# A change to a kernel

A Trainium2 kernel in raw Bass. Each change is traced through the code before it is run; then its result is given, and at the end why.

## The inputs

From the reference program:

~~~python
D_MODEL = 1024
BATCH = 1
SEQ = 512
DEPTH = 1
DEC_BATCH = 8
DEC_SEQ = 4
PAST_LEN = 4096
PAGE_SIZE = 128
HEAD_DIM = 64
Q_BLOCK = 128
NSA_HEADS = 8
NSA_KV_GROUPS = 2
NSA_HPG = NSA_HEADS // NSA_KV_GROUPS
CMP_LEN = 32
CMP_STRIDE = 16
CMP_HIDDEN = 2 * HEAD_DIM
SLC_LEN = 64
SLC_TOPN = 16
SLC_Q_BLOCK = 64
NSA_WIN = 512
FORCE_BONUS = 1.0e4
RWKV_HEADS = 8
RWKV_W = RWKV_HEADS * HEAD_DIM
R_DECAY = 64
R_ICLR = 64
R_GATE = 128
SHIFT_W = 3 * RWKV_W + R_DECAY + R_ICLR + R_GATE
GN_EPS = 64e-5
DIL_CONFIGS = ((128, 1), (512, 4), (2048, 16))
DIL_HPG = 4
DIL_HEADS = DIL_HPG * len(DIL_CONFIGS)
DIL_W = DIL_HEADS * HEAD_DIM
FF_HIDDEN = -(-8 * D_MODEL // (3 * 256)) * 256
NSA_Q = NSA_HEADS * HEAD_DIM
NSA_KV = 2 * NSA_KV_GROUPS * HEAD_DIM
NSA_GATE = 3 * NSA_HEADS
IN_SPLITS = (NSA_Q, NSA_KV, NSA_KV, NSA_KV, NSA_GATE, SHIFT_W, DIL_W, DIL_W, DIL_W, 3 * D_MODEL)
IN_W = sum(IN_SPLITS)
DEEPNORM_ALPHA = (2 * DEPTH) ** 0.25
DEEPNORM_BETA = (8 * DEPTH) ** -0.25
~~~

The reference program's inputs, by name, type and shape:

~~~text
x_prompt: float32 [1, 512, 1024]
x_sample: float32 [8, 4, 1024]
cache_nsa_cmp: float32 [1, 320, 2, 2, 128, 64]
cache_nsa_slc: float32 [1, 320, 2, 2, 128, 64]
cache_nsa_win: float32 [1, 8, 2, 2, 512, 64]
state_rwkv: float32 [1, 8, 8, 64, 64]
state_rwkv_shift: float32 [1, 8, 1, 1792]
cache_dil0: float32 [1, 8, 2, 4, 128, 64]
cache_dil1: float32 [1, 8, 2, 4, 512, 64]
cache_dil2: float32 [1, 8, 2, 4, 2048, 64]
page_table: int32 [8, 32]
c_prompt: float32 [1, 1024]
c_sample: float32 [8, 1024]
w_ada: float32 [1, 1024, 6144]
b_ada: float32 [1, 6144]
w_in: float32 [1, 1024, 8472]
phi_w1: float32 [1, 2, 32, 64, 128]
phi_pe: float32 [1, 2, 32, 64]
phi_w2: float32 [1, 2, 128, 64]
rw_mu: float32 [1, 1792]
rw_w0: float32 [1, 512]
rw_w2: float32 [1, 64, 512]
rw_a0: float32 [1, 512]
rw_a2: float32 [1, 64, 512]
rw_g2: float32 [1, 128, 512]
rw_kk: float32 [1, 512]
rw_ka: float32 [1, 512]
rw_rk: float32 [1, 8, 64]
rw_gn_g: float32 [1, 512]
rw_gn_b: float32 [1, 512]
w_br_a: float32 [1, 512, 1024]
w_br_b: float32 [1, 512, 1024]
w_br_c: float32 [1, 256, 1024]
w_o: float32 [1, 1024, 1024]
ln1_g: float32 [1, 1024]
ln1_b: float32 [1, 1024]
ln2_g: float32 [1, 1024]
ln2_b: float32 [1, 1024]
w_ffn1: float32 [1, 1024, 5632]
w_ffn2: float32 [1, 2816, 1024]
~~~

## The kernel

This version passes the check below. Parts that the changes do not touch are left out, as marked.

~~~python
import math
from contextlib import ExitStack
import numpy as np
import concourse.bass as bass
from concourse import mybir
P = 128
D = 1024
KD = D // P
SEQ = 512
DB, DT = 8, 4
NS = DB * DT
NT = SEQ + NS
HN = NT // 2
# ... lines 14 to 20 left out
FF = 2816
ALPHA = 2.0 ** 0.25
GN_EPS = 64e-5
LN_EPS = 1e-5
# ... lines 25 to 43 left out
TILES = {}
# ... lines 45 to 58 left out
PROW = {}
_r = 0
for _n, _c in PROWS:
    PROW[_n] = _r
# ... lines 63 to 66 left out
class Chain:
    def __init__(self, eng, sem):
        self.eng, self.sem, self.n = eng, sem, 0
    def __call__(self, ins):
        ins.then_inc(self.sem, 1)
        self.n += 1
        self.eng.wait_ge(self.sem, self.n)
# ... lines 74 to 83 left out
def sb_maker(nc, ctx, phase):
    return lambda name, shape, dt=F32: ctx.enter_context(nc.sbuf_tensor(f"{phase}_{name}", shape, dt))
def ps_maker(nc, ctx, phase):
    return lambda name, shape: ctx.enter_context(nc.psum_tensor(f"{phase}_{name}", shape, F32))
def conditioning(nc, a, m):
    with ExitStack() as ctx:
        sem, sb, ps = (f(nc, ctx, "ada") for f in (sem_maker, sb_maker, ps_maker))
        xtok = sb("xtok", [P, 5, D])
        hT = sb("hT", [P, KD, NT])
        xT = sb("xT", [P, KD, NT])
# ... lines 94 to 102 left out
        loaded = sem("loaded")
# ... lines 104 to 106 left out
        vch, modulated, high, saved = sem("vch"), sem("modulated"), sem("high"), sem("saved")
# ... lines 108 to 132 left out
            def _(act):
                act.wait_ge(loaded, NLOAD)
                nc.scalar.activation(c9[:, :], c9[:, :], ACT.Silu).then_inc(silu, 1)
                act.wait_ge(modulated, 1)
                for k in range(KD):
                    nc.scalar.activation(m["hh"][:, k], hT[:, k], ACT.Copy).then_inc(high, 1)
# ... lines 139 to 165 left out
                dve.tensor_copy(m["prm"][:, :], psc[:, 0:NPROW]).then_inc(cev, 1)
# ... lines 167 to 178 left out
                chain(dve.tensor_scalar(m["modT"][:, KD:2 * KD, :], m["modT"][:, KD:2 * KD, :], 1.0, None, ALU.add))
# ... lines 180 to 199 left out
        r = dve.tensor_tensor(m["modT"][:, t0 + 4 * j:t0 + 4 * j + 4, :],
                              turned.rearrange("p (i j c) -> p j i c", i=4, j=4)[:, j, :, 0:1 + DB],
                              m["prm"][:, PROW["b_ada"] + t0 + 4 * j:PROW["b_ada"] + t0 + 4 * j + 4]
                              .unsqueeze(2).to_broadcast([P, 4, 1 + DB]), ALU.add)
# ... lines 204 to 213 left out
def split_high(eng, hi, x):
    return eng.tensor_copy(hi, x)
def split_low(eng, lo, x, hi):
    return eng.tensor_tensor(lo, x, hi.bitcast(F32), ALU.subtract)
def split_product(pe, out, w, x, first, last):
    parts = ((w[0], x[0]), (w[0], x[1]), (w[1], x[0]))
    for n, (l, r) in enumerate(parts):
        for h in range(2):
            i = pe.matmul(out[:, h, 0:HN], l, r[:, h * HN:(h + 1) * HN], start=(first and n == 0), stop=(last and n == 2))
    return i
# ... lines 224 to 226 left out
        first = min(heads, key=lambda x: (x[0], x[1]))
# ... lines 228 to 240 left out
        sem, sb, ps = (f(nc, ctx, "inp") for f in (sem_maker, sb_maker, ps_maker))
# ... lines 242 to 244 left out
        of = lambda name: [n for n, x in enumerate(self.tiles) if 0 <= x[1] - TILE0[name] < TILES[name]]
        self.shift, self.gates = of("pb"), of("ga")
# ... lines 247 to 250 left out
        self.wh, self.wl = sb("wh", [P, 2, KD, P], F32R), sb("wl", [P, 2, KD, P], F32R)
# ... lines 252 to 255 left out
        self.acc = ps("acc", [P, 2, 512])
        self.tb = ps("tb", [P, 512])
        self.loaded = [sem(f"w{i}") for i in range(self.NW)]
        self.high, self.low, self.done, self.evac, self.turned, self.kept, self.sig = (
            sem(s) for s in ("high", "low", "done", "evac", "turned", "kept", "sig"))
        self.stored = [sem(f"st{i}") for i in range(3)]
# ... lines 262 to 264 left out
        self.ch = sem("ch")
    def at(self, n, k=0.0):
# ... lines 267 to 282 left out
        for n, (c, t, rows) in enumerate(self.tiles):
# ... lines 284 to 317 left out
        ident, acc, o = self.m["ident"], self.acc, self.o
# ... lines 319 to 335 left out
        for n, (c, t, rows) in enumerate(self.tiles):
# ... lines 337 to 390 left out
        for n, (c, t, rows) in enumerate(self.tiles):
# ... lines 392 to 406 left out
    def vector(self, dve):
        for n, (c, t, rows) in enumerate(self.tiles):
            yield self.at(n - 1, -0.4) if n else self.at(0) - 0.9
            dve.wait_ge(self.high, n + 1)
            split_low(dve, self.wl[:, n % 2, :, 0:rows], self.w[:, n % self.NW, :, 0:rows], self.wh[:, n % 2, :, 0:rows]).then_inc(self.low, 1)
# ... lines 412 to 418 left out
    for g, (win, _) in enumerate(DIL):
# ... lines 420 to 425 left out
        rows = TM[SEQ + b * DT:SEQ + (b + 1) * DT]
# ... lines 427 to 432 left out
        for g, (win, _) in enumerate(DIL):
# ... lines 434 to 442 left out
    for name, w, heads, rows, cut in (("dil2", 2048, 8, 1, 28), ("dil1", 512, 8, 4, 4), ("win", 512, 4, 4, 4), ("dil0", 128, 8, 16, 1)):
        src = a["cache_nsa_win" if name == "win" else f"cache_{name}"][0].rearrange("b v h t d -> (b v h) (t d)")
        dst = a[f"o_{name}_s"][0].rearrange("b v h t d -> (b v h) (t d)")
# ... lines 446 to 451 left out
    first, last = 15, len(proj.tiles) - 2
    for i, (dst, src) in enumerate(pieces):
# ... lines 454 to 457 left out
def head_sums(pe, out, ones, x, ready=None):
# ... lines 459 to 461 left out
def halves(ap):
    return ap.rearrange("p (h c) -> p h c", h=2)
# ... lines 464 to 472 left out
class Mixer:
    def __init__(self, nc, a, m, ctx, proj):
        sem, sb, ps = (f(nc, ctx, "rw") for f in (sem_maker, sb_maker, ps_maker))
# ... lines 476 to 478 left out
        self.omka, self.eps = sb("omka", [P, 4]), sb("eps", [P, 1])
# ... lines 480 to 482 left out
        self.ld, self.av, self.tmp, self.cum = (sb(n, [P, 4, P]) for n in ("ld", "av", "tmp", "cum"))
# ... lines 484 to 493 left out
        self.S = sb("S", [P, 4, HD])
        self.X1, self.U = sb("X1", [P, 512]), sb("U", [P, 512])
        self.sq = sb("sq", [P, 4, P])
        flat = lambda x: x.rearrange("p h c -> p (h c)")
# ... lines 498 to 502 left out
        self.B, self.C, self.D = ps("B", [P, 2, 512]), ps("C", [P, 2, 512]), ps("D", [P, 512])
        self.uses = 0
        self.pach, self.sach, self.nach = (sem(n) for n in ("pach", "sach", "nach"))
        self.consts, self.sht, self.ch, self.free = (sem(n) for n in ("consts", "sht", "ch", "free"))
        self.pbl, self.mixed, self.squashed, self.lora, self.lorad, self.squares, self.summed, self.rooted = (
            sem(n) for n in ("pbl", "mixed", "squashed", "lora", "lorad", "squares", "summed", "rooted"))
        self.bonused, self.bsum, self.cumd, self.exps, self.final, self.turned, self.tkept = (
            sem(n) for n in ("bonused", "bsum", "cumd", "exps", "final", "turned", "tkept"))
# ... lines 511 to 513 left out
        self.s0, self.x1, self.x1k, self.osp, self.ok, self.u, self.uk, self.sd, self.sk, self.od, self.oadd, self.cch = (
            sem(n) for n in ("s0", "x1", "x1k", "osp", "ok", "u", "uk", "sd", "sk", "od", "oadd", "cch"))
        self.mean, self.cen, self.var, self.std, self.gated, self.normed, self.nch, self.back, self.fin, self.fink = (
            sem(n) for n in ("mean", "cen", "var", "std", "gated", "normed", "nch", "back", "fin", "fink"))
    at = staticmethod(lambda h: (slice((h % 2) * 64, (h % 2) * 64 + 64), h // 2))
    pos = staticmethod(lambda h: (h % 2) * 4 + h // 2)
    def rows(self, name):
        return self.m["prm"][:, PROW[name]:PROW[name] + 4]
# ... lines 522 to 573 left out
        m, D, xm = self.m, self.D, self.xm
# ... lines 575 to 619 left out
        nc, D, m = self.nc, self.D, self.m
# ... lines 621 to 662 left out
        m, D, xm, pbt, tmp, kk, kp, bb = self.m, self.D, self.xm, self.pbt, self.tmp, self.kk, self.kp, self.bb
        prm = m["prm"]
# ... lines 665 to 737 left out
        pos, at = self.pos, self.at
# ... lines 739 to 800 left out
        split = lambda x: x.rearrange("p (a f) c -> p a f c", a=2)
# ... lines 802 to 837 left out
        pos, at, C, S = self.pos, self.at, self.C, self.S
# ... lines 839 to 907 left out
    def state_vector(self, dve):
        C, S = self.C, self.S
# ... lines 910 to 931 left out
        m, D, ones = self.m, self.D, self.m["headones"]
# ... lines 933 to 995 left out
    def __init__(self, nc, a, m, ot, sem, sb):
        self.a, self.out, self.ot = a, m["sample_state_out"], ot
        self.S = sb("sS", [P, self.HR, HD])
        self.tmp = sb("stmp", [P, self.HH, HD])[:, :, :]
        self.qs = sb("sq_", [P, DT, 6, HD])
        self.q = [self.qs[:, t] for t in range(DT)]
        self.vs = sb("vs", [P, DT, self.HR])
        self.sa = sb("sa", [P, self.HR])
        self.o = sb("o", [P, DT, self.HR])
        self.loaded, self.ch, self.done, self.back = (sem(s) for s in ("sloaded", "sch", "sdone", "sback"))
# ... lines 1006 to 1060 left out
        sem, sb = (f(nc, ctx, "rws") for f in (sem_maker, sb_maker))
# ... lines 1062 to 1066 left out
            def _(sp):
                weave(proj.sync(sp), mix.sync(sp))
                proj.finish(sp)
                sp.wait_ge(m["prompt_state_out"], 16)
            @block.tensor
            def _(pe):
                weave(proj.tensor(pe), mix.prepare_tensor(pe), mix.chunk_tensor(pe), mix.state_tensor(pe), mix.norm_tensor(pe))
            @block.scalar
            def _(act):
                weave(proj.scalar(act), mix.prepare_scalar(act), mix.chunk_scalar(act), mix.state_scalar(act), mix.norm_scalar(act))
            @block.vector
            def _(dve):
                weave(proj.vector(dve), mix.prepare_vector(dve), mix.chunk_vector(dve), mix.state_vector(dve), mix.norm_vector(dve),
                      mix.sample.vector(dve, PROLOGUE + 2, 10))
            @block.gpsimd
            def _(pool):
                weave(mix.pool(pool), shift_caches(pool, proj, a, m["copied"]))
class Compression:
# ... lines 1085 to 1087 left out
        sem, sb, ps = (f(nc, ctx, "cmp") for f in (sem_maker, sb_maker, ps_maker))
        self.nc, self.a, self.m = nc, a, m
        self.work = [(s, c) for s in range(DB - 1) for c in range(4)] + [(s, c) for c in range(4) for s in (DB, DB - 1)]
        self.steps = [w for w, (s, c) in enumerate(self.work) if s < DB]
        self.nhalf = lambda s: 2 if s < DB else 1
        self.rows = lambda s: P if s < DB else SEQ // 16
# ... lines 1094 to 1104 left out
        first = sb("R", [P, 4, 2, 1024])
# ... lines 1106 to 1114 left out
        self.pT = ps("pT", [P, 4, 512])
# ... lines 1116 to 1232 left out
    def scalar(self, act):
        nc = self.nc
        def high(w):
            if w >= 2:
                act.wait_ge(self.hd, w - 1)
            for k, at, x in self.keep_at(w):
                act.wait_ge(self.turned, k + 1)
                nc.scalar.activation(self.RTh[at], x, ACT.Copy).then_inc(self.high, 1)
# ... lines 1241 to 1243 left out
        for w in range(len(self.steps)):
# ... lines 1245 to 1254 left out
            nc.scalar.activation(self.hid[:, w % 2, 0:nw], self.pH[:, w % 2, 0:nw], ACT.Gelu_apprx_tanh,
                                 bias=self.hc[:, c // 2:c // 2 + 1]).then_inc(self.act, 1)
    def vector(self, dve):
        m, pt = self.m, self.pt
        ch = Chain(dve, self.ix)
# ... lines 1260 to 1280 left out
        def low(k, at, x):
            dve.wait_ge(self.high, k + 1)
            split_low(dve, self.RTl[at], x, self.RTh[at]).then_inc(self.kept, 1)
# ... lines 1284 to 1313 left out
class Dilated:
    NK = 129
    PIECE = 43
    NB = 3
    def __init__(self, nc, a, m, ctx, cmp):
# ... lines 1319 to 1341 left out
    def load(self, eng, i):
        g, v, p = self.order[i]
        a, done = self.a, self.here[i % self.NB]
# ... lines 1345 to 1349 left out
        for h in range(4):
            if g > 0 and p == 2:
                eng.dma_start(buf[NS * h:NS * (h + 1), self.NK - 1 - n0, :], a["TM"][SEQ:NT, c + h * HD:c + (h + 1) * HD]).then_inc(done, 16)
            for t in range(DT):
                dst = buf[NS * h + t:NS * (h + 1):DT]
# ... lines 1355 to 1363 left out
    def sync(self, sp):
# ... lines 1365 to 1379 left out
        last = len(self.order) - self.NB + 1
# ... lines 1381 to 1397 left out
    def tensor(self, pe):
        m, cmp = self.m, self.cmp
        yield -2
        pe.wait_ge(self.fl, 16)
        pe.wait_ge(cmp.pek, 1)
        for n in range(6):
            i = pe.transpose((cmp.pH if n < 4 else cmp.pK)[0:NS, 1, (n % 4) * P:(n % 4 + 1) * P], self.qf[:, n, :], m["ident"][:, :])
        i.then_inc(self.qtr, 1)
        pe.wait_ge(self.qk, 2)
        yield 50
        pe.wait_ge(self.fin, 1)
        pe.wait_ge(cmp.ok, len(cmp.steps))
        pe.transpose(cmp.pK[0:HD, 0, 0:P], self.oo[:, :], m["ident"][:, :]).then_inc(self.ft, 1)
    def scalar(self, act):
        nc, s, st = self.nc, self.s, self.st
        for g in range(3):
            yield self.at(self.order.index((g, 0, 2)), 1.7)
            act.wait_ge(self.sx, g + 1)
            nc.scalar.activation(s[:, g, :], s[:, g, :], ACT.Exp, bias=st[:, 0, g:g + 1], accum_out=st[:, 1, g:g + 1]).then_inc(self.ex, 1)
        yield self.at(len(self.order), -0.2)
        act.wait_ge(self.sx, 4)
        nc.scalar.activation(st[:, 3, :], st[:, 0, :], ACT.Exp, scale=-1.0, bias=self.tot[:, 0:1]).then_inc(self.ex, 1)
        yield 50
        qA = prompt_tiles(self.m)["qA"]
        act.wait_ge(self.m["queries_in"], 32)
        nc.scalar.activation(qA, qA, ACT.Copy, scale=HD ** -0.5).then_inc(self.m["queries_scaled"], 1)
    def vector(self, dve):
# ... lines 1425 to 1432 left out
        for i, (g, v, p) in enumerate(self.order):
# ... lines 1434 to 1439 left out
            if v == 0:
# ... lines 1441 to 1443 left out
                dve.sem_inc(self.used, 1)
# ... lines 1445 to 1448 left out
            else:
# ... lines 1450 to 1453 left out
                dve.sem_inc(self.used, 1)
# ... lines 1455 to 1481 left out
def compress_and_dilate(nc, a, m):
    with ExitStack() as ctx:
        cmp = Compression(nc, a, m, ctx)
        dil = Dilated(nc, a, m, ctx, cmp)
        with nc.Block() as block:
            @block.sync
            def _(sp):
                cmp.sync(sp)
                dil.sync(sp)
            @block.gpsimd
            def _(pool):
                cmp.pool(pool)
            @block.tensor
            def _(pe):
                weave(cmp.tensor(pe), dil.tensor(pe))
            @block.scalar
            def _(act):
                weave(cmp.scalar(act), dil.scalar(act))
# ... lines 1500 to 1587 stand in the diff
    with ExitStack() as ctx:
        sem, sb, ps = (f(nc, ctx, "mrg") for f in (sem_maker, sb_maker, ps_maker))
        w = sb("w", [P, 3, NB, P])
        wh, wl = sb("wh", [P, 2, NB, P], F32R), sb("wl", [P, 2, NB, P], F32R)
        xh, xl = sb("xh", [P, NB, NT], F32R), sb("xl", [P, NB, NT], F32R)
        mh, ml = sb("mh", [P, KD, NT], F32R), sb("ml", [P, KD, NT], F32R)
        gt = sb("gt", [P, 6, NT])
        t1 = sb("t1", [P, NT])
        t2 = sb("t2", [P, NT])
        acc = ps("acc", [P, 4, 2, 512])
        xloaded, xhigh, xlow, whigh, wlow, sig, done, used, ch, out, oused, merged = (
# ... lines 1599 to 1604 stand in the diff
        with nc.Block() as block:
            @block.sync
            def _(sp):
                def load(i):
# ... lines 1609 to 1611 left out
                    if i >= KD:
                        sp.dma_start(w[:, i % 3, 0:KD, :], a["w_o"][0].rearrange("(k p) n -> p k n", p=P)[:, :, n * P:(n + 1) * P]).then_inc(loaded[i % 3], 16)
                        return
                    at = 0
                    for name, _, nk in BR:
                        sp.dma_start(w[:, i % 3, at:at + nk, :],
                                     a[name][0].rearrange("(k p) n -> p k n", p=P)[:, :, n * P:(n + 1) * P]).then_inc(loaded[i % 3], 16)
                        at += nk
                def gates(n):
                    if n >= 2:
                        sp.wait_ge(used, 3 * (n - 1))
# ... lines 1623 to 1625 left out
                for n in range(KD):
                    load(n)
                    gates(n)
                    if n == 2:
                        for k in range(KD):
# ... lines 1631 to 1636 stand in the diff
                    act.wait_ge(loaded[i % 3], arrived(i))
                    if i >= 2:
                        act.wait_ge(done if i < KD + 2 else out, 3 * (i - 1) if i < KD + 2 else i - KD - 1)
                    nc.scalar.activation(wh[:, i % 2, 0:chunks(i)], w[:, i % 3, 0:chunks(i)], ACT.Copy).then_inc(whigh, 1)
                at = 0
                for _, src, nk in BR:
                    nc.scalar.activation(xh[:, at:at + nk, :], m[src][:, :, :], ACT.Copy).then_inc(xhigh, 1)
                    at += nk
                    if at == 4:
                        weights(0)
                for n in range(KD):
                    act.wait_ge(gl[n % 2], 48 * (n // 2 + 1))
                    nc.scalar.activation(gt[:, 3 * (n % 2):3 * (n % 2) + 3, :], gt[:, 3 * (n % 2):3 * (n % 2) + 3, :], ACT.Sigmoid).then_inc(sig, 1)
# ... lines 1650 to 1655 stand in the diff
                    at = 0
                    pe.wait_ge(wlow, n + 1)
                    for b, (_, src, nk) in enumerate(BR):
                        u = 3 * n + b
                        if n == 0:
                            pe.wait_ge(xlow, b + 1)
                        if u >= 4:
                            pe.wait_ge(used, u - 3)
                        for k in range(nk):
                            i = split_product(pe, acc[:, u % 4], (wh[:, n % 2, at + k], wl[:, n % 2, at + k]),
                                              (xh[:, at + k], xl[:, at + k]), k == 0, k == nk - 1)
                        i.then_inc(done, 1)
                        at += nk
                for n in range(KD):
                    pe.wait_ge(wlow, KD + n + 1)
                    pe.wait_ge(used, 3 * KD)
                    if n >= 4:
                        pe.wait_ge(oused, n - 3)
                    for k in range(KD):
                        if n == 0:
# ... lines 1676 to 1681 stand in the diff
                def weights(i):
                    dve.wait_ge(whigh, i + 1)
                    split_low(dve, wl[:, i % 2, 0:chunks(i)], w[:, i % 3, 0:chunks(i)], wh[:, i % 2, 0:chunks(i)]).then_inc(wlow, 1)
                at = 0
                for b, (_, src, nk) in enumerate(BR):
                    dve.wait_ge(xhigh, b + 1)
                    split_low(dve, xl[:, at:at + nk, :], m[src][:, :, :], xh[:, at:at + nk, :]).then_inc(xlow, 1)
                    at += nk
                    if b == 0:
                        weights(0)
                for n in range(KD):
# ... lines 1693 to 1697 left out
                    dve.wait_ge(done, u + 1)
                    c(dve.tensor_tensor(halves(t1[:, :]), ac(u), g(0), ALU.mult))
                    dve.sem_inc(used, 1)
                    dve.wait_ge(done, u + 2)
                    c(dve.tensor_tensor(halves(t2[:, :]), ac(u + 1), g(1), ALU.mult))
                    dve.sem_inc(used, 1)
                    c(dve.tensor_tensor(t1[:, :], t1[:, :], t2[:, :], ALU.add))
                    dve.wait_ge(done, u + 3)
                    c(dve.tensor_tensor(halves(t2[:, :]), ac(u + 2), g(2), ALU.mult))
                    dve.sem_inc(used, 1)
                    c(dve.tensor_tensor(t1[:, :], t1[:, :], t2[:, :], ALU.add))
# ... lines 1709 to 1722 stand in the diff
    PIECES += [(n, 2, k0, min(KD, NF - k0)) for n in range(KD) for k0 in range(0, NF, KD)]
    PER_N = -(-NF // KD)
    N1 = 2 * NF
# ... lines 1726 to 1752 stand in the diff
                    elif i == N1:
                        pe.wait_ge(used, NF)
                    elif k0 == 0 and t >= 4:
# ... lines 1756 to 1816 stand in the diff
    units = [(qt, "A", h) for qt in range(4) for h in range(8)] + [(qt, "C", h) for qt in range(4) for h in range(4)]
    NU = len(units)
    mod_at = [4 + l for l in range(KD)] + [17 + l for l in range(KD)]
    turn_at = [mod_at[KD - 1] + 3, mod_at[2 * KD - 1] + 3]
    outs = [(31, 0, 4), (33, 4, 4), (35, 8, 4), (38, 12, 4), (46, 16, 4), (53, 20, 4)]
    with ExitStack() as ctx:
        sem, sb, ps = (f(nc, ctx, "pat") for f in (sem_maker, sb_maker, ps_maker))
# ... lines 1824 to 1828 left out
        pT = sb("pT", [P, 2, 3, SEQ])
# ... lines 1830 to 1838 left out
        qs, sc, sr, sx, sxt, ex, ee, tr, tk, pv, oe, ch = (
            sem(n) for n in ("qs", "sc", "sr", "sx", "sxt", "ex", "ee", "tr", "tk", "pv", "oe", "ch"))
        wl = [sem(f"wl{i}") for i in range(4)]
# ... lines 1842 to 1862 left out
        with nc.Block() as block:
            @block.sync
            def _(sp):
                for buf, name in ((qC, "qc"), (kC, "kc")):
                    t = TILE0[name] * P
                    sp.dma_start(buf[:, :, :], a["PT"][t:t + 768, 0:SEQ].rearrange("(n p) t -> p n t", p=P)).then_inc(loadedC, 16)
                c = TM_COL["vc"]
                sp.dma_start(vC[:, :, :], a["TM"][0:SEQ, c:c + 768].rearrange("(k p) c -> p k c", p=P)).then_inc(loadedC, 16)
                for l in range(2 * KD):
                    if l >= 4:
                        sp.wait_ge(mstep, l - 3)
                    t = (2 + 2 * (l // KD)) * KD * P
                    sp.dma_start(wada[:, l % 4, :], a["w_ada"][0, l % KD * P:(l % KD + 1) * P, t:t + ADA_W]).then_inc(wl[l % 4], 16)
                new_cache_rows(sp, a, m["token_rows_out"])
            @block.tensor
            def _(pe):
# ... lines 1879 to 1903 left out
                def out(n):
                    _, first, count = outs[n]
# ... lines 1906 to 1943 left out
            def _(act):
                for i in range(NU + 6):
# ... lines 1946 to 1974 left out
                    if i < NU:
# ... lines 1976 to 1980 left out
                        if units[i][1] == "C":
                            act.wait_ge(sxt, others(i) + 1)
                            nc.scalar.activation(st[:, i % 6, 3, 0:3], st[:, i % 6, 0, 0:3], ACT.Exp, scale=-1.0,
                                                 bias=tot[:, i % 6, 0:1]).then_inc(ee, 1)
            @block.vector
            def _(dve):
# ... lines 1987 to 2003 left out
                def weights(u):
                    qt, kind, h = units[u]
                    dve.wait_ge(ex, 3 * u + 3)
                    den, w, e = (st[:, u % 6, j, 0:3] for j in (1, 2, 3))
                    if kind == "A":
                        g = m["gateP"][:, qt, 3 * h:3 * h + 3]
                        c(dve.tensor_scalar(den, den, 1e-30, None, ALU.max))
                        c(dve.reciprocal(den, den))
                        c(dve.tensor_tensor(w, den, g, ALU.mult))
                    else:
                        dve.wait_ge(ee, others(u) + 1)
                        c(dve.tensor_tensor(den, den, e, ALU.mult))
                        c(dve.tensor_reduce(tot[:, u % 6, 1:2], den, AX, ALU.add))
                        c(dve.reciprocal(tot[:, u % 6, 1:2], tot[:, u % 6, 1:2]))
                        c(dve.tensor_scalar(w, e, tot[:, u % 6, 1:2], None, ALU.mult))
# ... lines 2019 to 2049 left out
def sample_nsa(nc, a, m):
# ... lines 2051 to 2053 left out
    with ExitStack() as ctx:
        sem, sb, ps = (f(nc, ctx, "sna") for f in (sem_maker, sb_maker, ps_maker))
# ... lines 2056 to 2123 left out
        with nc.Block() as block:
# ... lines 2125 to 2210 left out
            def _(pe):
# ... lines 2212 to 2313 left out
                def selected():
                    banks = (pA, pB)
# ... lines 2316 to 2419 left out
            def _(dve):
                c = Chain(dve, ch)
                def first():
# ... lines 2423 to 2539 left out
                def last():
# ... lines 2541 to 2553 left out
def build(nc, a):
    with ExitStack() as ctx:
        def sb(name, shape, dt=F32):
            return ctx.enter_context(nc.sbuf_tensor(name, shape, dt))
# ... lines 2558 to 2563 left out
        for name in ("copied", "shift_rows_out", "token_rows_out", "sample_state_out", "prompt_state_out", "y_out0", "y_out1",
                     "queries_in", "queries_scaled", "keys_in"):
            m[name] = ctx.enter_context(nc.semaphore(name))
        with ExitStack() as mixer:
            m["obT"] = mixer.enter_context(nc.sbuf_tensor("obT", [P, 4, NT], F32))
# ... lines 2569 to 2573 left out
            for name, chunks in (("oaT", 4), ("ocT", 2)):
                m[name] = mixer.enter_context(nc.sbuf_tensor(name, [P, chunks, NT], F32))
            with ExitStack() as nsa:
                m["kcvc"] = nsa.enter_context(nc.sbuf_tensor("kcvc", [P, 2 * (DB + 1) * 256], F32))
                m["kcT"] = m["kcvc"][:, 0:(DB + 1) * 256].rearrange("p (s w) -> p s w", s=DB + 1)
                m["vc"] = m["kcvc"][:, (DB + 1) * 256:].rearrange("p (s h c) -> p s h c", s=DB + 1, h=2)
                m["idx"] = nsa.enter_context(nc.sbuf_tensor("idx", [P, 4, 2 * DB], I32))
                with ExitStack() as prompt:
                    m["shared"] = prompt.enter_context(nc.sbuf_tensor("shared", [P, Dilated.NB * Dilated.PIECE * HD], F32))
                    compress_and_dilate(nc, a, m)
# ... lines 2584 to 2589 stand in the diff
def finish(nc, a, m):
    with nc.Block() as block:
        @block.sync
        def _(sp):
            sp.wait_ge(m["copied"], 16 * len(cache_pieces(a)))
            sp.wait_ge(m["token_rows_out"], 16 * NEW_ROW_STORES)
FIRST = [conditioning, project_and_mix]
def constants():
# ... lines 2598 to 2650 left out
def kernel(**inputs):
# ... lines 2652 to 2661 left out
    for i, (shape, name) in enumerate(_OUTS):
        args["o_" + name] = nc.dram_tensor(f"out_{i}_dram", shape, F32, kind="ExternalOutput").ap()
# ... lines 2664 to 2668 left out
~~~

## The check

Each version is built for the chip and then run in the instruction-level simulator with its race detector on. The run must end, and the outputs must be finite and agree with the reference within bounds. A version can fail by a data race, a semaphore race, a deadlock, NaN or inf, wrong values, a read of memory that it has not written, or a refusal by the build. The simulator fills memory that was never written with NaN and refuses most reads of bytes that still belong to an earlier tile.

## Change 1, to the kernel above

~~~diff
--- before.py
+++ after.py
@@ -1500,88 +1500,56 @@
             @block.vector
             def _(dve):
                 weave(cmp.vector(dve), dil.vector(dve))
-def layer_norm_t(nc, a, m, tag, xin, out_tokens=None, gain="ln1"):
-    prm = m["prm"]
-    with ExitStack() as ctx:
-        sem, sb, ps = (f(nc, ctx, tag) for f in (sem_maker, sb_maker, ps_maker))
-        ones = sb("ones", [P, P])
-        eps = sb("eps", [P, 1])
-        mu = sb("mu", [P, NT])
-        sq = sb("sq", [P, 2, NT])
-        acc = ps("acc", [P, 2, 2, 512])
-        y = sb("y", [P, 2, 512])
-        pT = ps("pT", [P, 2, 512])
-        ch, o1, summed, cen, var, std, ready, turned, kept = (sem(s) for s in (
-            "ch", "o1", "summed", "cen", "var", "std", "ready", "turned", "kept"))
-        stored = [m["y_out0"], m["y_out1"]]
-        work = [(t, h) for t in range(5) for h in range(2)] if out_tokens else []
-        rows = lambda t: P if t < 4 else NS
-        with nc.Block() as block:
-            @block.tensor
-            def _(pe):
-                pe.wait_ge(o1, 1)
-                for k in range(KD):
-                    for h in range(2):
-                        i = pe.matmul(acc[:, 0, h, 0:HN], ones[:, :], xin[:, k, h * HN:(h + 1) * HN], start=(k == 0), stop=(k == KD - 1))
-                i.then_inc(summed, 1)
-                for k in range(KD):
-                    pe.wait_ge(cen, k + 1)
-                    for h in range(2):
-                        i = pe.matmul(acc[:, 1, h, 0:HN], ones[:, :], sq[:, k % 2, h * HN:(h + 1) * HN], start=(k == 0), stop=(k == KD - 1))
-                    i.then_inc(var, 1)
-                for w, (t, h) in enumerate(work):
-                    if w == 0:
-                        pe.wait_ge(ready, KD)
-                    if w >= 2:
-                        pe.wait_ge(kept, w - 1)
-                    for j in range(4):
-                        i = pe.transpose(pT[0:rows(t), w % 2, j * P:(j + 1) * P], xin[:, 4 * h + j, t * P:t * P + rows(t)], m["ident"][:, :])
-                    i.then_inc(turned, 1)
-            @block.scalar
-            def _(act):
-                act.wait_ge(var, KD)
-                nc.scalar.activation(halves(sq[:, 0]), acc[:, 1, :, 0:HN], ACT.Sqrt, bias=eps[:, :], scale=1.0 / D).then_inc(std, 1)
-                if work:
-                    for w, (t, h) in enumerate(work):
-                        act.wait_ge(kept, w + 1)
-                        if t < 4:
-                            dst = a[out_tokens[0]][0, t * P:(t + 1) * P, h * 512:(h + 1) * 512]
-                        else:
-                            dst = a[out_tokens[1]].rearrange("b t d -> (b t) d")[:, h * 512:(h + 1) * 512]
-                        act.dma_start(dst, y[0:rows(t), w % 2, :]).then_inc(stored[w % 2], 16)
-                    for s in range(2):
-                        act.wait_ge(stored[s], 16 * (len(work) // 2))
-            @block.vector
-            def _(dve):
-                c = Chain(dve, ch)
-                c(dve.memset(eps[:, :], LN_EPS))
-                dve.memset(ones[:, :], 1.0).then_inc(o1, 1)
-                dve.wait_ge(summed, 1)
-                c(dve.tensor_scalar(halves(mu[:, :]), acc[:, 0, :, 0:HN], -1.0 / D, None, ALU.mult))
-                for k in range(KD):
-                    c(dve.tensor_tensor(xin[:, k], xin[:, k], mu[:, :], ALU.add))
-                    if k >= 2:
-                        dve.wait_ge(var, k - 1)
-                    dve.tensor_tensor(sq[:, k % 2], xin[:, k], xin[:, k], ALU.mult).then_inc(cen, 1)
-                dve.wait_ge(std, 1)
-                c(dve.reciprocal(mu[:, :], sq[:, 0]))
-                for k in range(KD):
-                    c(dve.tensor_tensor(xin[:, k], xin[:, k], mu[:, :], ALU.mult))
-                    g, b = PROW[gain + "_g"] + k, PROW[gain + "_b"] + k
-                    dve.tensor_scalar(xin[:, k], xin[:, k], prm[:, g:g + 1], prm[:, b:b + 1], ALU.mult, ALU.add).then_inc(ready, 1)
-                for w, (t, h) in enumerate(work):
-                    dve.wait_ge(turned, w + 1)
-                    if w >= 2:
-                        dve.wait_ge(stored[w % 2], 16 * (w // 2))
-                    dve.tensor_copy(y[0:rows(t), w % 2, :], pT[0:rows(t), w % 2, :]).then_inc(kept, 1)
+class Norm:
+    def __init__(self, m, sem, acc):
+        self.m, self.acc = m, acc
+        self.sq, self.ones, self.eps = m["oaT"][:, 0:3], m["oaT"][:, 3, 0:P], m["oaT"][:, 3, P:P + 1]
+        self.rstd, self.mu = m["obT"][:, 1], m["obT"][:, 2]
+        self.const, self.summed, self.centred, self.squared, self.var, self.std = (
+            sem(s) for s in ("nconst", "nsum", "ncen", "nsq", "nvar", "nstd"))
+    def constants(self, dve, c):
+        c(dve.memset(self.eps, LN_EPS))
+        c(dve.memset(self.ones, 1.0))
+        dve.sem_inc(self.const, 1)
+    def of(self, slot, x, k, pe, first, last):
+        for h in range(2):
+            i = pe.matmul(self.acc[:, slot, h, 0:HN], self.ones, x[:, h * HN:(h + 1) * HN], start=first, stop=last)
+        return i
+    def tensor(self, pe, residual):
+        pe.wait_ge(self.const, 1)
+        for k in range(KD):
+            pe.wait_ge(residual, max(5, k + 1))
+            i = self.of(0, self.m["xT"][:, k], k, pe, k == 0, k == KD - 1)
+        i.then_inc(self.summed, 1)
+        for k in range(KD):
+            pe.wait_ge(self.squared, k + 1)
+            self.of(1, self.sq[:, k % 3], k, pe, k == 0, k == KD - 1).then_inc(self.var, 1)
+    def warm(self, nc, act):
+        act.wait_ge(self.const, 1)
+        nc.scalar.activation(self.rstd[:, 0:1], self.eps, ACT.Sqrt)
+    def scalar(self, nc, act):
+        for k in range(KD):
+            act.wait_ge(self.centred, k + 1)
+            if k >= 3:
+                act.wait_ge(self.var, k - 2)
+            nc.scalar.activation(self.sq[:, k % 3], self.m["xT"][:, k], ACT.Square).then_inc(self.squared, 1)
+        act.wait_ge(self.var, KD)
+        nc.scalar.activation(halves(self.rstd), self.acc[:, 1, :, 0:HN], ACT.Sqrt, bias=self.eps, scale=1.0 / D).then_inc(self.std, 1)
+    def vector(self, dve, c):
+        dve.wait_ge(self.summed, 1)
+        c(dve.tensor_scalar(halves(self.mu), self.acc[:, 0, :, 0:HN], -1.0 / D, None, ALU.mult))
+        for k in range(KD):
+            dve.tensor_tensor(self.m["xT"][:, k], self.m["xT"][:, k], self.mu, ALU.add).then_inc(self.centred, 1)
+        dve.wait_ge(self.std, 1)
+        c(dve.reciprocal(self.rstd, self.rstd))
 def gated_residual(dve, c, x, n, acc, modT, gate, tmp):
     g = gate + n
-    flat = tmp
-    c(dve.tensor_copy(halves(flat), acc))
-    c(dve.tensor_scalar(flat[:, 0:SEQ], flat[:, 0:SEQ], modT[:, g, 0:1], None, ALU.mult))
-    s = flat[:, SEQ:NT].rearrange("p (b t) -> p b t", t=DT)
-    c(dve.tensor_tensor(s, s, modT[:, g, 1:9].unsqueeze(2).to_broadcast([P, DB, DT]), ALU.mult))
-    c(dve.scalar_tensor_tensor(x[:, n], x[:, n], ALPHA, flat, ALU.mult, ALU.add))
+    dve.tensor_scalar(tmp[:, 0:HN], acc[:, 0], modT[:, g, 0:1], None, ALU.mult).then_inc(c.sem, 1)
+    dve.tensor_scalar(tmp[:, HN:SEQ], acc[:, 1, 0:SEQ - HN], modT[:, g, 0:1], None, ALU.mult).then_inc(c.sem, 1)
+    c.n += 2
+    c(dve.tensor_tensor(tmp[:, SEQ:NT].rearrange("p (b t) -> p b t", t=DT), acc[:, 1, SEQ - HN:HN].rearrange("p (b t) -> p b t", t=DT),
+                        modT[:, g, 1:9].unsqueeze(2).to_broadcast([P, DB, DT]), ALU.mult))
+    c(dve.scalar_tensor_tensor(x[:, n], x[:, n], ALPHA, tmp, ALU.mult, ALU.add))
 def merge(nc, a, m):
     BR = (("w_br_a", "oaT", 4), ("w_br_b", "obT", 4), ("w_br_c", "ocT", 2))
     NB = 10
@@ -1599,6 +1567,10 @@
             sem(s) for s in ("xl", "xhigh", "xlow", "whigh", "wlow", "sig", "done", "used", "ch", "out", "oused", "merged"))
         gl = [sem(f"g{i}") for i in range(2)]
         loaded = [sem(f"w{i}") for i in range(3)]
+        fload = [sem(f"f{i}") for i in range(3)]
+        fhigh = sem("fhigh")
+        norm = Norm(m, sem, acc)
+        w1r = a["w_ffn1"][0].rearrange("(k p) n -> p k n", p=P)
         def arrived(i):
             return 16 * sum(3 if j < KD else 1 for j in range(i % 3, i + 1, 3))
         chunks = lambda i: NB if i < KD else KD
@@ -1631,6 +1603,10 @@
                             sp.dma_start(m["xT"][:, k, :], saved_rows(a, k)).then_inc(xloaded, 16)
                 for n in range(KD):
                     load(KD + n)
+                    if n == 2:
+                        for j in range(3):
+                            at = (j % 2) * FF + j // 2 * P
+                            sp.dma_start(m["fw"][:, j], w1r[:, :, at:at + P]).then_inc(fload[j], 16)
             @block.scalar
             def _(act):
                 def weights(i):
@@ -1650,6 +1626,12 @@
                     weights(n + 1)
                 for i in range(KD + 1, 2 * KD):
                     weights(i)
+                    if KD + 3 <= i < KD + 6:
+                        j = i - KD - 3
+                        act.wait_ge(fload[j], 16)
+                        nc.scalar.activation(m["fwh"][:, j], m["fw"][:, j], ACT.Copy).then_inc(fhigh, 1)
+                norm.warm(nc, act)
+                norm.scalar(nc, act)
             @block.tensor
             def _(pe):
                 for n in range(KD):
@@ -1676,6 +1658,7 @@
                             pe.wait_ge(merged, k + 1)
                         i = split_product(pe, acc[:, n % 4], (wh[:, n % 2, k], wl[:, n % 2, k]), (mh[:, k], ml[:, k]), k == 0, k == KD - 1)
                     i.then_inc(out, 1)
+                norm.tensor(pe, oused)
             @block.vector
             def _(dve):
                 c = Chain(dve, ch)
@@ -1709,14 +1692,18 @@
                     c(split_high(dve, mh[:, n], t1[:, :]))
                     c(split_low(dve, ml[:, n], t1[:, :], mh[:, n]))
                     dve.sem_inc(merged, 1)
+                norm.constants(dve, c)
                 dve.wait_ge(xloaded, 16 * KD)
                 for n in range(KD):
                     if n + 1 < KD:
                         weights(KD + n + 1)
+                    if 4 <= n < 7:
+                        dve.wait_ge(fhigh, n - 3)
+                        c(split_low(dve, m["fwl"][:, n - 4], m["fw"][:, n - 4], m["fwh"][:, n - 4]))
                     dve.wait_ge(out, n + 1)
                     gated_residual(dve, c, m["xT"], n, acc[:, n % 4, :, 0:HN], m["modT"], 2 * KD, t1[:, :])
                     dve.sem_inc(oused, 1)
-    layer_norm_t(nc, a, m, "ln1", m["xT"])
+                norm.vector(dve, c)
 def feed_forward(nc, a, m):
     NF = FF // P
     PIECES = [(t, u, 0, KD) for t in range(NF) for u in range(2)]
@@ -1726,27 +1713,58 @@
     with ExitStack() as ctx:
         sem, sb, ps = (f(nc, ctx, "ffn") for f in (sem_maker, sb_maker, ps_maker))
         fh, fl = sb("fh", [P, NF, NT], F32R), sb("fl", [P, NF, NT], F32R)
-        w = sb("w", [P, 3, KD, P])
-        wh, wl = sb("wh", [P, 3, KD, P], F32R), sb("wl", [P, 3, KD, P], F32R)
+        w, wh, wl = m["fw"], m["fwh"], m["fwl"]
         sil, tmp = m["ocT"], m["obT"][:, 0]
         acc = ps("acc", [P, 4, 2, 512])
         hh, hl = sb("hh", [P, KD, NT], F32R), sb("hl", [P, KD, NT], F32R)
         loaded = [sem(f"w{i}") for i in range(3)]
-        hsplit, wsplit, done, sd, used, used2, ch = (sem(s) for s in ("hsplit", "wsplit", "done", "sd", "used", "used2", "ch"))
+        hsplit, whigh, wsplit, done, sd, used, used2, ch = (sem(s) for s in ("hsplit", "whigh", "wsplit", "done", "sd", "used", "used2", "ch"))
+        scaled, gained, shifted, finished, hhigh = (sem(s) for s in ("scaled", "gained", "shifted", "finished", "hhigh"))
+        scaled2, gained2, turned = (sem(s) for s in ("scaled2", "gained2", "turned"))
+        kept = [sem("kept0"), sem("kept1")]
+        stored = [m["y_out0"], m["y_out1"]]
+        norm = Norm(m, sem, acc)
+        prm = m["prm"]
+        tmps = (m["obT"][:, 0], m["obT"][:, 3], m["ocT"][:, 0])
+        rows = lambda t: P if t < 4 else NS
+        work = [(t, h) for h in range(2) for t in range(5)]
+        ys = [w[:, :, :, :].rearrange("p i k n -> p (i k n)")[:, 512 * i:512 * i + 512] for i in range(6)]
+        ys += [m["oaT"][:, :, :].rearrange("p k t -> p (k t)")[:, 512 * i:512 * i + 512] for i in range(4)]
+        banks = acc[:, :, :, :].rearrange("p s h x -> p (s h) x")
+        gain = lambda tag, k: (prm[:, PROW[tag + "_g"] + k:PROW[tag + "_g"] + k + 1], prm[:, PROW[tag + "_b"] + k:PROW[tag + "_b"] + k + 1])
         w1r = a["w_ffn1"][0].rearrange("(k p) n -> p k n", p=P)
         w2r = a["w_ffn2"][0].rearrange("(k p) n -> p k n", p=P)
         with nc.Block() as block:
             @block.sync
             def _(sp):
                 for i, (t, u, k0, nk) in enumerate(PIECES):
-                    if i >= 3:
-                        sp.wait_ge(wsplit, i - 2)
+                    if i < 3:
+                        continue
+                    if i >= 6:
+                        sp.wait_ge(wsplit, i - 5)
                     src = w2r[:, k0:k0 + nk, t * P:(t + 1) * P] if u == 2 else w1r[:, :, u * FF + t * P:u * FF + (t + 1) * P]
                     sp.dma_start(w[:, i % 3, 0:nk, :], src).then_inc(loaded[i % 3], 16)
+                for j, (t, h) in enumerate(work):
+                    sp.wait_ge(kept[j % 2], j // 2 + 1)
+                    if t < 4:
+                        dst = a["o_y_p"][0, t * P:(t + 1) * P, h * 512:(h + 1) * 512]
+                    else:
+                        dst = a["o_y_s"].rearrange("b t d -> (b t) d")[:, h * 512:(h + 1) * 512]
+                    sp.dma_start(dst, ys[j][0:rows(t), :]).then_inc(stored[j % 2], 16)
+                for s in range(2):
+                    sp.wait_ge(stored[s], 16 * (len(work) // 2))
             @block.tensor
             def _(pe):
+                for k in range(KD):
+                    pe.wait_ge(hsplit, k + 1)
+                    for i in range(3):
+                        n = split_product(pe, acc[:, i], (wh[:, i, k], wl[:, i, k]), (hh[:, k], hl[:, k]), k == 0, k == KD - 1)
+                        if k == KD - 1:
+                            n.then_inc(done, 1)
                 for i, (t, u, k0, nk) in enumerate(PIECES):
-                    pe.wait_ge(wsplit, i + 1)
+                    if i < 3:
+                        continue
+                    pe.wait_ge(wsplit, i - 2)
                     if i < N1:
                         if i >= 4:
                             pe.wait_ge(used, (i - 4) // 2 + 1)
@@ -1756,61 +1774,122 @@
                         pe.wait_ge(used2, t - 3)
                     slot = t % 4 if u == 2 else i % 4
                     for k in range(nk):
-                        if i == 0:
-                            pe.wait_ge(hsplit, k + 1)
                         x = (fh[:, k0 + k], fl[:, k0 + k]) if u == 2 else (hh[:, k], hl[:, k])
                         n = split_product(pe, acc[:, slot], (wh[:, i % 3, k], wl[:, i % 3, k]), x,
                                           k0 + k == 0, k0 + k == (NF if u == 2 else KD) - 1)
                     n.then_inc(done, 1)
+                norm.tensor(pe, used2)
+                pe.wait_ge(norm.std, 1)
+                for j, (t, h) in enumerate(work):
+                    if j % 5 == 0:
+                        pe.wait_ge(gained2, 4 * (h + 1))
+                    if j >= 8:
+                        pe.wait_ge(kept[j % 2], (j - 8) // 2 + 1)
+                    for x in range(4):
+                        i = pe.transpose(banks[0:rows(t), j % 8, x * P:(x + 1) * P], m["xT"][:, 4 * h + x, t * P:t * P + rows(t)], m["ident"][:, :])
+                    i.then_inc(turned, 1)
             @block.scalar
             def _(act):
+                def shift(k):
+                    g, b = gain("ln1", k)
+                    act.wait_ge(scaled, k + 1)
+                    nc.scalar.activation(m["xT"][:, k], m["xT"][:, k], ACT.Identity, bias=b, scale=g).then_inc(gained, 1)
+                    act.wait_ge(gained, k + 1)
+                    if k >= 3:
+                        act.wait_ge(hsplit, k - 2)
+                    nc.scalar.activation(tmps[k % 3][:, 0:SEQ], m["xT"][:, k, 0:SEQ], ACT.Identity,
+                                         bias=m["modT"][:, 3 * KD + k, 0:1], scale=m["modT"][:, 4 * KD + k, 0:1]).then_inc(shifted, 1)
+                def high(k):
+                    act.wait_ge(shifted, k + 1)
+                    act.wait_ge(finished, k + 1)
+                    nc.scalar.activation(hh[:, k], tmps[k % 3], ACT.Copy).then_inc(hhigh, 1)
+                def weights(i):
+                    nk = PIECES[i][3]
+                    act.wait_ge(loaded[i % 3], 16 * (i // 3))
+                    act.wait_ge(done, i - 2)
+                    nc.scalar.activation(wh[:, i % 3, 0:nk], w[:, i % 3, 0:nk], ACT.Copy).then_inc(whigh, 1)
+                shift(0)
+                for k in range(KD):
+                    if k + 1 < KD:
+                        shift(k + 1)
+                    high(k)
+                weights(3)
                 for t in range(NF):
                     act.wait_ge(done, 2 * t + 1)
                     if t >= 2:
                         act.wait_ge(used, t - 1)
                     nc.scalar.activation(halves(sil[:, t % 2]), acc[:, 2 * t % 4, :, 0:HN], ACT.Silu).then_inc(sd, 1)
+                    for i in range(2 * t + 4, min(2 * t + 6, N1 + 3)):
+                        weights(i)
+                for i in range(N1 + 3, len(PIECES)):
+                    weights(i)
+                norm.warm(nc, act)
+                norm.scalar(nc, act)
+                for k in range(KD):
+                    g, b = gain("ln2", k)
+                    act.wait_ge(scaled2, k + 1)
+                    nc.scalar.activation(m["xT"][:, k], m["xT"][:, k], ACT.Identity, bias=b, scale=g).then_inc(gained2, 1)
+                for j, (t, h) in enumerate(work):
+                    if j % 2:
+                        act.wait_ge(turned, j + 1)
+                        nc.scalar.activation(ys[j][0:rows(t), :], banks[0:rows(t), j % 8, :], ACT.Copy).then_inc(kept[1], 1)
             @block.vector
             def _(dve):
                 c = Chain(dve, ch)
+                by_seq = lambda x: x[:, SEQ:NT].rearrange("p (b t) -> p b t", t=DT)
+                of_seq = lambda t: m["modT"][:, t, 1:9].unsqueeze(2).to_broadcast([P, DB, DT])
+                def scale(k):
+                    dve.tensor_tensor(m["xT"][:, k], m["xT"][:, k], norm.rstd, ALU.mult).then_inc(scaled, 1)
+                def sampled(k):
+                    t = tmps[k % 3]
+                    dve.wait_ge(gained, k + 1)
+                    c(dve.tensor_tensor(by_seq(t), by_seq(m["xT"][:, k]), of_seq(4 * KD + k), ALU.mult))
+                    c(dve.tensor_tensor(by_seq(t), by_seq(t), of_seq(3 * KD + k), ALU.add))
+                    dve.sem_inc(finished, 1)
+                def low(k):
+                    dve.wait_ge(hhigh, k + 1)
+                    split_low(dve, hl[:, k], tmps[k % 3], hh[:, k]).then_inc(hsplit, 1)
+                scale(0)
+                scale(1)
                 for k in range(KD):
-                    scale, shift = 4 * KD + k, 3 * KD + k
-                    c(dve.tensor_scalar(tmp[:, 0:SEQ], m["xT"][:, k, 0:SEQ], m["modT"][:, scale, 0:1], m["modT"][:, shift, 0:1],
-                                        ALU.mult, ALU.add))
-                    by_seq = lambda x: x[:, SEQ:NT].rearrange("p (b t) -> p b t", t=DT)
-                    of_seq = lambda t: m["modT"][:, t, 1:9].unsqueeze(2).to_broadcast([P, DB, DT])
-                    c(dve.tensor_tensor(by_seq(tmp), by_seq(m["xT"][:, k]), of_seq(scale), ALU.mult))
-                    c(dve.tensor_tensor(by_seq(tmp), by_seq(tmp), of_seq(shift), ALU.add))
-                    c(split_high(dve, hh[:, k], tmp[:, :]))
-                    c(split_low(dve, hl[:, k], tmp[:, :], hh[:, k]))
-                    dve.sem_inc(hsplit, 1)
+                    if k >= 3:
+                        dve.wait_ge(hsplit, k - 2)
+                    sampled(k)
+                    if k:
+                        low(k - 1)
+                    if k + 2 < KD:
+                        scale(k + 2)
+                low(KD - 1)
                 def split(i):
                     nk = PIECES[i][3]
-                    dve.wait_ge(loaded[i % 3], 16 * (i // 3 + 1))
-                    if i >= 3:
-                        dve.wait_ge(done, i - 2)
-                    c(split_high(dve, wh[:, i % 3, 0:nk], w[:, i % 3, 0:nk]))
+                    dve.wait_ge(whigh, i - 2)
                     split_low(dve, wl[:, i % 3, 0:nk], w[:, i % 3, 0:nk], wh[:, i % 3, 0:nk]).then_inc(wsplit, 1)
-                split(0)
-                split(1)
+                split(3)
                 for t in range(NF):
-                    if t + 1 < NF:
-                        split(2 * t + 2)
-                        split(2 * t + 3)
                     dve.wait_ge(sd, t + 1)
                     dve.wait_ge(done, 2 * t + 2)
                     c(dve.tensor_tensor(halves(tmp[:, :]), acc[:, (2 * t + 1) % 4, :, 0:HN], halves(sil[:, t % 2]), ALU.mult))
                     c(split_high(dve, fh[:, t], tmp[:, :]))
                     c(split_low(dve, fl[:, t], tmp[:, :], fh[:, t]))
                     dve.sem_inc(used, 1)
-                for n in range(-1, KD):
-                    for i in range(N1 + PER_N * (n + 1), min(len(PIECES), N1 + PER_N * (n + 2))):
+                    for i in range(2 * t + 4, min(2 * t + 6, N1 + 3)):
                         split(i)
-                    if n < 0:
-                        continue
+                norm.constants(dve, c)
+                at = N1 + 3
+                for n in range(KD):
+                    while at < min(len(PIECES), N1 + PER_N * (n + 1) + 3):
+                        split(at)
+                        at += 1
                     dve.wait_ge(done, N1 + PER_N * (n + 1))
                     gated_residual(dve, c, m["xT"], n, acc[:, n % 4, :, 0:HN], m["modT"], 5 * KD, tmp[:, :])
                     dve.sem_inc(used2, 1)
-    layer_norm_t(nc, a, m, "ln2", m["xT"], out_tokens=("o_y_p", "o_y_s"), gain="ln2")
+                norm.vector(dve, c)
+                for k in range(KD):
+                    dve.tensor_tensor(m["xT"][:, k], m["xT"][:, k], norm.rstd, ALU.mult).then_inc(scaled2, 1)
+                for j, (t, h) in enumerate(work):
+                    if j % 2 == 0:
+                        dve.wait_ge(turned, j + 1)
+                        dve.tensor_copy(ys[j][0:rows(t), :], banks[0:rows(t), j % 8, :]).then_inc(kept[0], 1)
 def prompt_attention(nc, a, m):
     SA = slopes(GRP * HPG)
     SC = slopes(12)
@@ -2584,6 +2663,9 @@
                     prompt_attention(nc, a, m)
                 sample_nsa(nc, a, m)
             m["xT"] = mixer.enter_context(nc.sbuf_tensor("xT", [P, KD, NT], F32))
+            m["fw"] = mixer.enter_context(nc.sbuf_tensor("fw", [P, 3, KD, P], F32))
+            for name in ("fwh", "fwl"):
+                m[name] = mixer.enter_context(nc.sbuf_tensor(name, [P, 3, KD, P], F32R))
             merge(nc, a, m)
             feed_forward(nc, a, m)
         finish(nc, a, m)
~~~

### Trace

1. The hunks in order.
- `layer_norm_t` is removed and `Norm` added. It places `sq`, `ones`, `eps` in `oaT`, `rstd` and `mu` in `obT[:,1]` and `obT[:,2]`, and has six semaphores.
- `gated_residual` reads PSUM directly in three instructions before the final one.
- `merge` gains `fload`, `fhigh`, loads of `m["fw"]`, its splits to `fwh`/`fwl`, and the norm's statistics.
- `feed_forward` takes its weight buffers from `m`, moves high splits to ACT, pipelines gain, shift and modulation over `tmps`, and does the last norm and output in the same block through `banks` and `ys`.
- `build` allocates `fw`, `fwh`, `fwl` (3·8·128 fp32 each) before `merge`.

2. Space. In `merge`: w 15360, wh+wl 20480, xh+xl 43520, mh+ml 34816, gt 13056, t1+t2 4352, total 131584. Adding xT 17408, oaT+obT+ocT 21760 and fw/fwh/fwl 36864 gives 207616. The old `feed_forward` held 95744 (fh, fl) + 34816 (hh, hl) + 36864 + 17408 + 21760 = 206592 beside the same outer tensors. The peak of these two phases therefore rises by 1024 bytes. The Trainium skill's SBUF page gives about 208 KiB, leaving about 5,200 bytes for outer tensors. Visible ones are small: modT 48·9·4 = 1728, and ident probably 512. The rest of `build` is left out, so a small risk stays open. PSUM `acc` is 4·2·2 KiB, exactly 8 banks, in both phases.

3. Does `Norm` overwrite branch inputs in `merge`? `norm.constants` follows DVE's first loop, after DVE waited `xhigh` 1..3 (ACT reads done) and issued its own `split_low` reads, with many chained instructions between. ACT's `warm` writes `rstd[:,0:1]` after `const` 1, which follows those reads. The eps read by `warm` follows the chained memset. These accesses are ordered.

4. `gated_residual`: `acc[:,0]` gives 272 columns for tmp 0:272; `acc[:,1,0:240]` fills 272:512; `acc[:,1,240:272]` gives the 32 sample columns. The first two instructions each increment `c.sem`, `c.n += 2`, and the next `c(...)` waits for all three. The final read of tmp is covered, and `oused` comes after all PSUM reads. Each operation has at most one PSUM tensor input.

5. The early weights. `at = (j % 2) * FF + j // 2 * P` gives 0, 2816, 128, matching PIECES 0, 1, 2. ACT copies j = 0,1,2 after `weights(11..13)`. DVE at n = 4,5,6 waits `fhigh` 1,2,3. Could this cycle? `weights(13)` needs `out` 4, that is n = 3, which needs `wlow` 12 from DVE's trip n = 2 and no `oused`. It is available before DVE reaches n = 6, so no cycle forms.

6. Norm in `merge`. PE waits `oused >= max(5, k+1)`; slot 0 last served n = 4, whose read is counted by 5. Slot 1 served n = 5, and its first use waits `squared`, behind `centred`, `summed` and `oused` 8. For sq slot k%3, ACT at k = 3 waits `var` 1 and at k = 7 waits `var` 5, meaning k = 4 was read. `std` follows `var` 8. Does `warm` race with the full Sqrt write? Both are on ACT, whose queue is strict FIFO, with the semaphore round trip through PE between them.

7. Start of `feed_forward`. DVE: scale0, scale1, sampled0, scale2, sampled1, low0, scale3, sampled2, low1. ACT: shift0, shift1, high0, shift2, high1, shift3. high0 needs `finished` 1, given by sampled0. low0 needs `hhigh` 1. shift3's second half needs `hsplit` 1, from low0. DVE at k = 3 waits `hsplit` 1 then `gained` 4, which shift3 gives before its own `hsplit` wait. The last trip: sampled7 needs `gained` 8, from `scaled` 8 issued at k = 5. For a tmps slot, reuse at k+3 follows `low(k)`, and ACT's read precedes that through `hhigh`. The prompt and sample columns have separate writers, and `high` waits for both. No deadlock or race here.

8. Are the new ACT operands legal? Identity takes [P,1] bias and scale from `prm` and `modT`; the skill's ScalarE page allows per-partition pointer operands for both. Square writes SBUF fp32. The gain/shift arithmetic equals the old `x*g+b`, and the modulation indices 4·KD and 3·KD are the former ones.

9. PE's first block writes slots 0,1,2 over k and increments `done` three times at k = 7. Piece 3 waits `wsplit` 1, from `split(3)`. Loader: pieces 3..5 overwrite `fw` after the merge block; piece 6 waits `wsplit` 1, meaning `split(3)` has read slot 0. ACT waits `loaded` 16·(i//3): 16 for 3, 32 for 6. Slot reuse of wh needs `done` i−2, which counts piece i−3. DVE waits `whigh` i−2. All the offsets agree.

10. Cycle check of the first phase. t = 0: ACT does weights 3, Silu, weights 4 and 5 (`done` 2, 3). DVE split3, `used` 1, split4, split5. Piece 4 needs `used` 1 and `wsplit` 2, so `done` reaches 5 for weights(7). At t = 20, weights(45) needs `done` 43: piece 42 needs `wsplit` 40, made at t = 19, and `used` 20, also made. At t = 21 DVE needs `done` 44 (piece 43, `wsplit` 41), then `range(46, 47)` splits piece 46 only. These waits all have earlier producers.

11. Second phase. n = 0 splits 47, 48, 49; the last needs `done` 47, piece 46, whose `wsplit` is 44. Then DVE waits `done` 47. n = 4's first piece 56 needs `used2` 1. The final bound is 68 pieces. `done` ends at 68 = 44 + 24. It closes.

12. Is Silu's slot still being read? `sil` is `ocT`; ocT[:,0] also held tmps[2]. Silu waits `done` 1, which needs `hsplit` 8, so low(5) has finished.

13. Second norm: constants rewrite ones and eps long after the merge block's readers. `warm` waits for `const`, which follows DVE's scaling reads of rstd. PE waits `used2` ≥ 5 for slot 0. Centred and scaled values go DVE to ACT to PE through `scaled2` and `gained2`; h = 0 needs 4 and h = 1 needs 8.

14. Transposes write bank j%8. Banks 0,1 held the mean, read before `std`; banks 2,3 held the variance, read by Sqrt before `std`, for which PE waits. j = 8 waits `kept[0]` 1, j = 9 waits `kept[1]` 1, the copies of j = 0 and 1. Each reader takes a bank other than the one PE is filling.

15. `ys`: fw has 3072 columns, six slices of 512; oaT has 2176, four slices to 2048. Does ys[9] (1536:2048) destroy ones (1632:1760) and eps (1760) too soon? Their readers, PE's variance matmuls and ACT's Sqrt, precede `std`. The weight readers in fw precede `used2` 8. The DMA of j waits `kept[j%2]` = j//2+1, and each stored semaphore gets five increments, 80 in total, which the wait asks for. Only the full total is waited on, so the skill's warning about shared DMA semaphores does not bite.

16. Weighing: no count, slot or bank is found unordered. The riskiest new access is the reuse of `oaT` for squares, constants and outputs; PE's `pe.wait_ge(norm.std, 1)`, which the output transposes and hence `turned` follow, closes it. What remains is the slim SBUF margin of step 2 and left-out allocations. The forecast is a pass.

Verdict before the run: it passes the check (chance of passing: 85 in 100).

### Result

The version passed the check. It also gave the right result on a Trainium2 chip.

## Why change 1 passed

A near version failed with a data race:

~~~text
RaceCondition: Single-core race (core 0)
WRITE(obT) without proper synchronization with prior op WRITE(obT) which is Activation instruction #1028, but this WRITE is only synchronized with Activation instructions through #1027.
Prior Instruction I-19011 : ACT Activation wait:S[mrg_nconst]>=1 out=[dt.float32@obT_set+1088:[[2176, 128], [1, 1]]] in=[dt.float32@oaT_set+1760:[[2176, 128], [1, 1]], 0, 1, 0] func=ActivationFunctionType.Sqrt 
[cut]
~~~

From that version to this one:

~~~diff
--- before.py
+++ after.py
@@ -1527,5 +1527,5 @@
     def warm(self, nc, act):
         act.wait_ge(self.const, 1)
-        nc.scalar.activation(self.mu[:, 0:1], self.eps, ACT.Sqrt)
+        nc.scalar.activation(self.rstd[:, 0:1], self.eps, ACT.Sqrt)
     def scalar(self, nc, act):
         for k in range(KD):
@@ -1816,11 +1816,11 @@
                 weights(3)
                 for t in range(NF):
-                    for i in (2 * t + 4, 2 * t + 5):
-                        weights(i)
                     act.wait_ge(done, 2 * t + 1)
                     if t >= 2:
                         act.wait_ge(used, t - 1)
                     nc.scalar.activation(halves(sil[:, t % 2]), acc[:, 2 * t % 4, :, 0:HN], ACT.Silu).then_inc(sd, 1)
-                for i in range(N1 + 2, len(PIECES)):
+                    for i in range(2 * t + 4, min(2 * t + 6, N1 + 3)):
+                        weights(i)
+                for i in range(N1 + 3, len(PIECES)):
                     weights(i)
                 norm.warm(nc, act)
@@ -1867,6 +1867,4 @@
                 split(3)
                 for t in range(NF):
-                    for i in (2 * t + 4, 2 * t + 5):
-                        split(i)
                     dve.wait_ge(sd, t + 1)
                     dve.wait_ge(done, 2 * t + 2)
@@ -1875,6 +1873,8 @@
                     c(split_low(dve, fl[:, t], tmp[:, :], fh[:, t]))
                     dve.sem_inc(used, 1)
+                    for i in range(2 * t + 4, min(2 * t + 6, N1 + 3)):
+                        split(i)
                 norm.constants(dve, c)
-                at = N1 + 2
+                at = N1 + 3
                 for n in range(KD):
                     while at < min(len(PIECES), N1 + PER_N * (n + 1) + 3):
~~~

The most fragile place is the table-warming ACTIVATE in `warm`, which carries no `then_inc`, so no other engine can wait for it directly. In this version it writes `self.rstd[:, 0:1]`. The next writer of that column is `scalar`'s own Sqrt over `halves(self.rstd)`, on the same engine, with the semaphore round trip through PE (`squared`, then `act.wait_ge(self.var, KD)`) between them. That Sqrt carries `.then_inc(self.std, 1)`, and DVE touches `rstd` only after `dve.wait_ge(self.std, 1)`.

The near version wrote `self.mu[:, 0:1]`. The message gives `obT_set+1088`; 2·544 = 1088, which is `obT[:, 2]`, that is `mu`. Its input `oaT_set+1760` is 3·544 + 128, which is `eps`, so the prior instruction I-19011 is the warm one (Activation #1028). The other WRITE is cut off; it is likely DVE's `tensor_scalar` into `halves(self.mu)`. That instruction waits only for `summed`, which PE raises after `const` and `residual`. ACT's first `squared` comes after `centred`, so nothing in that chain proves the warm write finished: hence "only synchronized with Activation instructions through #1027".

The rule is that a write by another engine needs a semaphore path from the earlier write's completion. It comes from the message and the skill's account of unsynchronised engines.

The trace in hindsight. The forecast was right. Step 6 comes nearest: it asks whether `warm` races with the full Sqrt write and names ACT's strict FIFO and the semaphore round trip through PE; it is the round trip that closes it. It does not follow `rstd` on to DVE's `reciprocal`, kept safe by `dve.wait_ge(self.std, 1)`, nor note that DVE writes `mu` before any later ACT signal. Step 16 ranked the reuse of `oaT` as riskiest, while the near run broke in `obT`.

Step 2 rested partly on left-out allocations, with about 5,200 bytes for the rest; the accepted build settles that doubt.

To carry over. When a dummy ACTIVATE without a semaphore is added to warm a table, check who next writes its output column and what proves the dummy write finished: here it is a buffer that ACT itself rewrites after the round trip through PE, and signals before DVE touches it.
